# A change to a kernel

A Trainium2 kernel in raw Bass. Each change is traced through the code before it is run; then its result is given, and at the end why.

## The inputs

From the reference program:

~~~python
D_MODEL = 1024
BATCH = 1
SEQ = 512
DEPTH = 1
D_MIX = D_MODEL
CONV_CH = D_MIX // 2
CONV_WIDTH = 31
FOX_HEADS = 8
FOX_HEAD_DIM = 64
FOX_WIDTH = FOX_HEADS * FOX_HEAD_DIM
Q_BLOCK = 128
N_MEM = 256
MEM_HEADS = 4
MEM_HEAD_DIM = 128
MEM_INNER = MEM_HEADS * MEM_HEAD_DIM
D_FF = 4 * D_MODEL
EPS = 1e-6
NEG_INF = -1e30
IN_COLS = 2 * CONV_CH + 3 * FOX_WIDTH + FOX_HEADS
DEPTH_2 = 2
CHUNK = 64
N_EVEN = (DEPTH_2 + 1) // 2
N_ODD = DEPTH_2 // 2
RMS_EPS = 1e-6
DIFF_HEADS = 4
DIFF_HEAD_DIM = 64
DIFF_V_DIM = 2 * DIFF_HEAD_DIM
DIFF_WIDTH = DIFF_HEADS * DIFF_V_DIM
POOL_WINDOWS = (2, 4, 8, 16)
POOL_GROUPS = len(POOL_WINDOWS)
POOL_WIDTH = D_MODEL // 2
POOL_GROUP_DIM = POOL_WIDTH // POOL_GROUPS
AB_IN_WIDTH = 3 * DIFF_WIDTH + POOL_WIDTH
AB_OUT_IN = DIFF_WIDTH + POOL_WIDTH
GLA_HEADS = 4
GLA_KEY_DIM = D_MODEL // 2
GLA_VAL_DIM = D_MODEL
GLA_HK = GLA_KEY_DIM // GLA_HEADS
GLA_HV = GLA_VAL_DIM // GLA_HEADS
GLA_GATE_RANK = 16
GLA_GATE_TEMP = 16.0
def setup_inputs(seed=0):
    out = dict(first_inputs(seed))
    for name, value in second_inputs(seed + 1).items():
        if name != "x":
            out[name + "_2"] = value
    return out
def setup_inputs(seed=0):
    import zlib
    import numpy as np
    out = dict(_drawn_inputs(seed))
    spreads = {}
    factors = {'conv_ln_b': 3.274,
     'norm_mix_2': 3.688,
     'norm_ffn_2': 3.549,
     'norm_final_2': 2.826,
     'ab_lambda_2': 8.0,
     'ab_subln_2': 8.0,
     'gla_b_gk_2': 2.965,
     'gla_norm_2': 8.0}
    for name, (base, spread) in spreads.items():
        noise = np.random.default_rng([zlib.crc32(name.encode()), seed]).standard_normal(out[name].shape)
        drawn = base * np.exp(spread * noise) if base else spread * noise
        out[name] = jnp.asarray(drawn.astype(out[name].dtype))
    for name, factor in factors.items():
        out[name] = (out[name] * factor).astype(out[name].dtype)
    return out
~~~

## The kernel

This version passes the check below. Parts that the changes do not touch are left out, as marked.

~~~python
import itertools
from contextlib import ExitStack
import concourse.bass as bass
from concourse import mybir
P = 128
D = 1024
KT = D // P
S = 512
TT = S // P
NMEM = 256
EPS = 1e-6
F32 = mybir.dt.float32
F32R = mybir.dt.float32r
BF16 = mybir.dt.bfloat16
U8 = mybir.dt.uint8
ALU = mybir.AluOpType
ACT = mybir.ActivationFunctionType
AX = mybir.AxisListType
VEC_LAYOUT = [("mix_pre", 8), ("mix_post", 8), ("mem_pre", 8), ("mem_post", 8), ("memkv", 8),
# ... lines 20 to 26 stand in the diff
    VEC[_n] = _at
    _at += _c
NVEC = _at
CONV_W = 31
PAD = CONV_W - 1
UW = S + PAD
NQ = 73
# ... lines 34 to 37 left out
def each(stages, kind, n):
    return [(f"{p}_{kind}", n) for p in stages]
# ... lines 40 to 46 left out
DIF_T, DIF_O, DIF_F = 4, (5, 6), 7
U_BANKS = (7, 6, 7, 7)
U_READ = {2: 0, 3: 1, 5: 2, 8: 3}
U_DOUBLE = 3
CK_BANKS = (5, 0, 1, 2)
Z_BANKS = (3, 4, 6, 7)
E_BANKS = (5, 2)
# ... lines 54 to 59 stand in the diff
LN_STAT = (6, 8)
LN_XC = 6
LN_SQ = 6
LN_RSQRT = 8
LN_NORM = 8
LN_GATE = 9
ACT_SCALED = 6
FAMILIES = {
# ... lines 68 to 86 left out
    "pv": [("fox_pv", 16), ("mem_pv", 16), ("dif_pv", 16)],
    "high": [("mem_high", 4), ("sub_high", 4), ("gla_high", 8)],
    "low": [("u_low", 4), ("mem_low", 4), ("sub_low", 4), ("gla_low", 8)],
    "read": [("m1_ga_read", 8), ("m1_q_read", 4), ("m1_k_read", 4), ("m1_mk_read", 2),
             ("m2_q_read", 4), ("b_bq_read", 4), ("b_bk_read", 4), ("c_cq_read", 4),
             ("c_ck_read", 4), ("c_cg_read", 8)],
    "quad": [("ga_quad", 3), ("v_quad", 3), ("mv_quad", 1), ("out_quad", 3), ("mq_quad", 3), ("m3_quad", 3),
# ... lines 94 to 102 stand in the diff
    "ln1": [("sg_ln1", 4), ("ff_ln1", 1), ("su_ln1", 4), ("cz_ln1", 4), ("cs_ln1", 8)],
    "elem": [("sg_arg", 4), ("ln_xc", 4), ("ln_norm", 4), ("dif_ocopy", 4),
             ("cz_log", 4), ("cs_arg", 8)],
    "gate": [("sg_done", 4), ("su_done", 4), ("cs_done", 8)],
}
for _kind in ("ln", "rb"):
    FAMILIES[_kind] = [("m1_" + _kind, 1), ("mm_" + _kind, 2)] + each(
# ... lines 110 to 123 left out
def build(nc, xT, memT, wstream, vecs, w_f, w_gk, gk_up, pool_w, bands, ident_d, masks_bf, gla_masks, out):
    ctx = ExitStack()
    with ctx:
        def sb(name, shape, dt=F32):
            return ctx.enter_context(nc.sbuf_tensor(name, shape, dt))
        sems = {}
        def sem(name):
            name = SHARED[name][0] if name in SHARED else name
            if name not in sems:
                sems[name] = ctx.enter_context(nc.semaphore(name))
            return sems[name]
        def nth(name, n):
            return n + SHARED[name][1] if name in SHARED else n
        X = sb("X", [P, KT, S])
        AH = sb("AH", [P, KT, S], F32R)
        AL = sb("AL", [P, KT, S], F32R)
        HH = sb("HH", [P, KT, S], F32R)
        HL = sb("HL", [P, KT, S], F32R)
        RAW = sb("RAW", [P, 4, 1024])
        WH = sb("WH", [P, 4, KT, P], F32R)
        WL = sb("WL", [P, 4, KT, P], F32R)
        Y = sb("Y", [P, KT, S])
        MIX = sb("MIX", [P, 20, S])
        TMP = sb("TMP", [P, 8, S])
        RB = sb("RB", [P, S])
        IDENT = sb("IDENT", [P, P])
        ONES = sb("ONES", [P, P])
# ... lines 151 to 157 stand in the diff
        VC = sb("VC", [P, NVEC])
        ST = sb("ST", [P, 16])
        MAXI = sb("MAXI", [P, 8])
        SUMI = sb("SUMI", [P, 8])
        RC = sb("RC", [P, 4])
        B = [ctx.enter_context(nc.psum_tensor(f"bank{i}", [P, S], F32)) for i in range(8)]
        Yf = Y[:].rearrange("p t n -> p (t n)")
        SUM = TMP[:, 6, :]
        def vec(name, i=0, n=1, parts=P):
            return VC[0:parts, VEC[name] + i:VEC[name] + i + n]
        def f32(ap):
            return ap.bitcast(F32)
# ... lines 170 to 180 left out
        def _(sp):
            sp.dma_start(RAW[:, 0, 0:S], wstream[0, 0, 0][:, 0:S]).then_inc(sem("raw_half"), 16)
            sp.dma_start(X[:, 0, :], xT[:, 0, :]).then_inc(sem("x_first"), 16)
            sp.dma_start(RAW[:, 0, S:2 * S], wstream[0, 0, 0][:, S:2 * S]).then_inc(sem("raw_first0"), 16)
            sp.dma_start(X[:, 1, :], xT[:, 1, :]).then_inc(sem("x_in0"), 16)
            for u in range(1, 4):
                sp.dma_start(RAW[:, u, :], wstream[0, u // 2, u % 2]).then_inc(sem(f"raw_first{u}"), 16)
                sp.dma_start(X[:, 2 * u:2 * u + 2, :], xT[:, 2 * u:2 * u + 2, :]).then_inc(sem(f"x_in{u}"), 16)
# ... lines 189 to 198 left out
        def _(pool):
# ... lines 200 to 203 left out
            def split(i, first):
                for s in range(4):
# ... lines 206 to 218 left out
                    nc.gpsimd.tensor_tensor(
                        WL[:, s, :, :].rearrange("p k n -> p (k n)"), RAW[:, s, :],
                        f32(WH[:, s, :, :].rearrange("p k n -> p (k n)")), ALU.subtract
# ... lines 222 to 224 left out
            for half, (landed, high, ready) in enumerate([("raw_half", "w_half", "half_split"), ("raw_first0", "w_high", "raw_split0")]):
# ... lines 226 to 231 left out
                nc.gpsimd.tensor_tensor(wl, raw, f32(wh), ALU.subtract).then_inc(sem(ready), 1)
# ... lines 233 to 239 left out
        MK = MIX[:, 16:18, :].rearrange("p t (h n) -> p (t h) n", n=NMEM)
# ... lines 241 to 269 left out
        def _(pe):
# ... lines 271 to 344 left out
            def stat(p, cols=False, bank=7):
                pe.wait_ge(sem(f"{p}_sum"), nth(f"{p}_sum", 7 if p in POST_SQ else 6))
                mm(B[bank][:], ONES[:], SUM, start=True, stop=True).then_inc(sem(f"{p}_stat"), 1)
                if cols:
                    for t in range(TT):
                        last = mm(B[6][:, t:t + 1], SUM[:, t * P:(t + 1) * P], ONES[:, 0:1],
                                  start=True, stop=True)
                    last.then_inc(sem(f"{p}_statc"), 1)
            def post_stat(p):
                pe.wait_ge(sem(f"{p}_ysum"), nth(f"{p}_ysum", 7))
                mm(B[7][:], ONES[:], SUM, start=True, stop=False)
                pe.wait_ge(sem(f"{p}_ysq"), nth(f"{p}_ysq", 8))
                mm(B[7][:], ONES[:], TMP[:, 5, :], start=False, stop=True).then_inc(sem(f"{p}_ystat"), 1)
            def attention(p, scores, values, o_place, ready=None):
# ... lines 359 to 361 left out
                for i in range(n_steps + LAG + 1):
# ... lines 363 to 382 left out
                    if 0 <= j < n_steps:
                        h, qt, kl = a["steps"][j]
                        tile = j // a["per_tile"]
                        if j % a["per_tile"] == 0 and tile >= 2:
                            pe.wait_ge(sem(a["ofree"]), nth(a["ofree"], tile - 1))
                        pe.wait_ge(sem(f"{p}_tcopy"), nth(f"{p}_tcopy", j + 1))
                        o = o_place(h, qt, B[a["ob"][tile % 2]])
                        for kb in range(kl // P):
# ... lines 391 to 412 stand in the diff
                    pe.wait_ge(sem("mm_sum"), nth("mm_sum", 5))
                elif j >= 2:
                    pe.wait_ge(sem("m1_q_read"), nth("m1_q_read", j - 1))
                unit(B[1 + j][:], a_high, a_low, n=U0["k"] + j)
            pe.wait_ge(sem("m1_q_read"), nth("m1_q_read", 3))
            mm(B[5][:, 0:NMEM], ONES[:], TMP[:, 4, 0:NMEM], start=True, stop=True).then_inc(sem("mm_stat"), 1)
            for t in range(2):
                last = mm(B[5][:, NMEM + t:NMEM + t + 1], TMP[:, 4, t * P:(t + 1) * P], ONES[:, 0:1],
                          start=True, stop=True)
            last.then_inc(sem("mm_stat"), 1)
# ... lines 423 to 428 left out
            def mem_projections():
                for j in range(4):
# ... lines 431 to 435 left out
                    o = B[3][:, (j % 2) * NMEM:(j % 2 + 1) * NMEM]
# ... lines 437 to 469 left out
            def out_first():
# ... lines 471 to 473 left out
                for k in range(4):
# ... lines 475 to 477 left out
                    for j in range(3):
                        wh = WH[:, k // 2, 4 * (k % 2) + j, :]
                        wl = WL[:, k // 2, 4 * (k % 2) + j, :]
                        mm(B[OUT_BANKS[j]][:], wh, AH[:, k, :], start=(k == 0), stop=False)
                        mm(B[OUT_BANKS[j]][:], wh, AL[:, k, :], start=False, stop=False)
                        mm(B[OUT_BANKS[j]][:], wl, AH[:, k, :], start=False, stop=False)
# ... lines 484 to 504 left out
            for i in range(len(fox) + 3):
# ... lines 506 to 525 left out
                if i == LN_STAT[0]:
                    pe.wait_ge(sem("ln_sum"), nth("ln_sum", 1))
                    mm(B[7][:], ONES[:], TMP[:, 3, :], start=True, stop=True).then_inc(sem("ln_stat"), 1)
                if i == LN_STAT[1]:
                    pe.wait_ge(sem("ln_sum"), nth("ln_sum", 2))
                    mm(B[7][:], ONES[:], TMP[:, 3, :], start=True, stop=True).then_inc(sem("ln_stat"), 1)
# ... lines 532 to 588 left out
            for j in range(4):
                s = j
                pe.wait_ge(sem(f"raw_split{s}"), nth(f"raw_split{s}", U0["mo"] // 4 + 1))
                for half in range(2):
# ... lines 593 to 602 left out
                    last.then_inc(sem("mo_half" if half == 0 else "unit_done"), 1)
# ... lines 604 to 610 left out
            def fin_stat(half):
                pe.wait_ge(sem("tail_sum"), nth("tail_sum", half + 1))
                mm(B[TAIL_STAT[half]][:, HALVES[half]], ONES[:], SUM[:, HALVES[half]], start=True, stop=True).then_inc(sem("tail_stat"), 1)
# ... lines 614 to 668 left out
            pe.wait_ge(sem("lam_prod"), nth("lam_prod", 1))
            pe.wait_ge(sem("b_rc"), nth("b_rc", 1))
            mm(B[6][:, 0:2], ONES[0:64, :], ST[0:64, 8:10], start=True, stop=True).then_inc(sem("lam_sum"), 1)
# ... lines 672 to 709 left out
                    pe.wait_ge(sem("pool_r"), nth("pool_r", g + 1))
# ... lines 711 to 775 left out
            pe.wait_ge(sem("c_wgk"), nth("c_wgk", 1))
# ... lines 777 to 949 left out
        def _(act):
# ... lines 951 to 954 left out
                nc.scalar.activation(buf, src, ACT.Ln, scale=1.0 / n, bias=vec("eps")).then_inc(sem(f"{p}_ln"), 1)
# ... lines 956 to 973 left out
                nc.scalar.activation(RC[:, 0:n], B[bank][:, 0:n], ACT.Ln, scale=1.0 / D, bias=vec("eps")).then_inc(sem(f"{p}_lnc"), 1)
# ... lines 975 to 1025 left out
                nc.scalar.activation(AH[:, t, :], X[:, t, :], ACT.Copy, scale=vec("mix_pre", t)).then_inc(sem("m1_ah"), 1)
                if t >= 2:
                    act.wait_ge(sem("m1_al"), nth("m1_al", t - 1))
                nc.scalar.activation(B[4 + t % 2][:], X[:, t, :], ACT.Copy, scale=vec("mix_pre", t)).then_inc(sem("m1_xg"), 1)
# ... lines 1030 to 1037 left out
            act.wait_ge(sem("gk_clear"), nth("gk_clear", 1))
            for g in range(4):
                act.dma_start(GT[32 * g:32 * g + 16, 1, :], gk_up).then_inc(sem("gkup_in"), 16)
# ... lines 1041 to 1044 left out
                act.wait_ge(sem("m1_ga_read"), nth("m1_ga_read", j + 1 if j < 2 else j + 3))
# ... lines 1046 to 1064 left out
                    act.wait_ge(sem("m1_ga_read"), nth("m1_ga_read", 8))
                elif t == 2:
                    act.wait_ge(sem("m1_f_z"), nth("m1_f_z", 1))
# ... lines 1068 to 1070 left out
            act.wait_ge(sem("m1_f_z"), nth("m1_f_z", 2))
# ... lines 1072 to 1082 left out
            act.wait_ge(sem("mm_stat"), nth("mm_stat", 2))
            nc.scalar.activation(TMP[:, 4, NMEM:S], B[5][:, 0:NMEM], ACT.Ln, scale=1.0 / D, bias=vec("eps")).then_inc(sem("mm_ln"), 1)
            nc.scalar.activation(ST[:, 0:2], B[5][:, NMEM:NMEM + 2], ACT.Ln, scale=1.0 / D, bias=vec("eps")).then_inc(sem("mm_ln"), 1)
# ... lines 1086 to 1168 left out
                  else act.wait_ge(sem("mo_half"), nth("mo_half", t // 2 + 1)), lambda t: B[t % 4])
# ... lines 1170 to 1205 left out
            act.wait_ge(sem("lam_sum"), nth("lam_sum", 1))
# ... lines 1207 to 1213 left out
            def pool_out(g):
# ... lines 1215 to 1217 left out
                nc.scalar.activation(Y[:, 6, :], B[DIF_F][:], ACT.Copy, scale=vec("pool_scale", g)).then_inc(sem("pool_hi"), 1)
# ... lines 1219 to 1223 left out
            def head_rsqrt(h):
                o = B[DIF_O[h % 2]][:]
                act.wait_ge(sem("sub_stat"), nth("sub_stat", h + 1))
                nc.scalar.activation(o, o, ACT.Ln, scale=1.0 / P, bias=vec("eps")).then_inc(sem("sub_ln"), 1)
# ... lines 1228 to 1315 left out
            def gate(j):
# ... lines 1317 to 1319 left out
                nc.scalar.activation(GT[:, j % 2, :], GT[:, j % 2, :], ACT.Exp).then_inc(sem("cs_done"), 1)
# ... lines 1321 to 1329 left out
            for h in range(4):
# ... lines 1331 to 1336 left out
                nc.scalar.activation(GT[:, 2, :], B[3][:], ACT.Square).then_inc(sem("gla_osq"), 1)
                nc.scalar.activation(GT[:, 3, :], B[4][:], ACT.Square).then_inc(sem("gla_osq"), 1)
                act.wait_ge(sem("gla_ostat"), nth("gla_ostat", h + 1))
                nc.scalar.activation(B[5][:], B[5][:], ACT.Ln, scale=1.0 / 256, bias=vec("eps")).then_inc(sem("gla_oln"), 1)
# ... lines 1341 to 1350 left out
            for t in range(KT - 2):
                act.wait_ge(sem("f1_x"), nth("f1_x", t + 1))
                nc.scalar.activation(Y[:, t, :], X[:, t, :], ACT.Square).then_inc(sem("fin_xsq"), 1)
            def tail_square(n):
                t, c = KT - 2 + n % 2, HALVES[n // 2]
                act.wait_ge(sem("tail_x"), nth("tail_x", n + 1))
                nc.scalar.activation(Y[:, t, c], X[:, t, c], ACT.Square).then_inc(sem("tail_sq"), 1)
            def tail_rsqrt(half):
                o = B[TAIL_STAT[half]][:, HALVES[half]]
                act.wait_ge(sem("tail_stat"), nth("tail_stat", half + 1))
                nc.scalar.activation(o, o, ACT.Ln, scale=1.0 / D, bias=vec("eps")).then_inc(sem("tail_ln"), 1)
# ... lines 1362 to 1370 left out
        def _(dve):
            v = nc.vector
            count = {}
            def done(ins, name):
                count[name] = count.get(name, 0) + 1
                return count[name]
            def own(ins, name):
                dve.wait_ge(sem(name), nth(name, done(ins, name)))
            def low(p, t, gain):
                dve.wait_ge(sem(f"{p}_ah"), nth(f"{p}_ah", t + 1))
                done(v.scalar_tensor_tensor(out=AL[:, t, :], in0=X[:, t, :], scalar=vec(gain, t),
                                            in1=f32(AH[:, t, :]), op0=ALU.mult, op1=ALU.subtract).then_inc(sem(f"{p}_al"), 1), f"{p}_al")
            def square_sum(p, t):
                if t == 3:
                    dve.wait_ge(sem(f"{p}_xsq"), nth(f"{p}_xsq", 4))
                    own(v.tensor_tensor(Y[:, 0:2, :], Y[:, 0:2, :], Y[:, 2:4, :], ALU.add).then_inc(sem(f"{p}_sum"), 1), f"{p}_sum")
                    done(v.tensor_tensor(SUM, Y[:, 0, :], Y[:, 1, :], ALU.add).then_inc(sem(f"{p}_sum"), 1), f"{p}_sum")
                elif t > 3:
                    dve.wait_ge(sem(f"{p}_xsq"), nth(f"{p}_xsq", t + 1))
                    dve.wait_ge(sem(f"{p}_sum"), nth(f"{p}_sum", t - 2))
                    own(v.tensor_tensor(SUM, SUM, Y[:, t, :], ALU.add).then_inc(sem(f"{p}_sum"), 1), f"{p}_sum")
            def read_rows(first, j, bank, name, dst, scale=1.0, rb=RB[:], in_quad=None):
# ... lines 1393 to 1396 left out
                if scale == 1.0:
                    ins = v.tensor_tensor(dst, bank, rb, ALU.mult)
                else:
                    ins = v.scalar_tensor_tensor(out=dst, in0=bank, scalar=scale, in1=rb, op0=ALU.mult, op1=ALU.mult)
                return done(ins.then_inc(sem(name), 1), name)
            def maxima(p, i):
# ... lines 1403 to 1405 left out
                for s in range(a["subs"]):
# ... lines 1407 to 1410 left out
                    done(v.tensor_reduce(MAXI[:, n % 8:n % 8 + 1], B[a["sbanks"][(i % rot) * a["subs"] + s]][:, 0:kl],
                                         AX.X, ALU.max, negate=True).then_inc(sem(f"{p}_max"), 1), f"{p}_max")
            def probabilities(p, i):
# ... lines 1414 to 1418 left out
                own(v.reciprocal(SUMI[:, n % 8:n % 8 + subs], SUMI[:, n % 8:n % 8 + subs]).then_inc(sem("dve_step"), 1), "dve_step")
# ... lines 1420 to 1422 left out
                else:
                    p1 = TMP[:, (i % 3) * subs + 1, 0:kl]
                    own(v.tensor_scalar(p1, p1, SUMI[:, n % 8 + 1:n % 8 + 2], ST[:, 12:13], ALU.mult, ALU.mult).then_inc(sem(f"{p}_recip"), 1), f"{p}_recip")
                    done(v.scalar_tensor_tensor(out=p0, in0=p0, scalar=SUMI[:, n % 8:n % 8 + 1], in1=p1,
                                                op0=ALU.mult, op1=ALU.subtract).then_inc(sem(f"{p}_probs"), 1), f"{p}_probs")
# ... lines 1428 to 1434 left out
                    if each:
                        each(i)
            def split_out(p, m, base):
                dve.wait_ge(sem(f"{p}_high"), nth(f"{p}_high", m + 1))
                done(v.tensor_tensor(HL[:, base + m, :], B[ATT[p]["ob"][m % 2]][:], f32(HH[:, base + m, :]),
                                     ALU.subtract).then_inc(sem(f"{p}_low"), 1), f"{p}_low")
            def sigmoid_arg(dst, src, buf):
# ... lines 1442 to 1448 stand in the diff
                own(v.tensor_tensor(SUM, SUM, B[POST_SQ["m1"][t % 2]][:], ALU.add).then_inc(sem("m1_sum"), 1), "m1_sum")
            for t in range(KT):
                dve.wait_ge(sem("m1_xg"), nth("m1_xg", t + 1))
                done(v.tensor_tensor(AL[:, t, :], B[4 + t % 2][:], f32(AH[:, t, :]), ALU.subtract).then_inc(sem("m1_al"), 1), "m1_al")
                if t >= 2:
# ... lines 1454 to 1461 stand in the diff
                for c in range(0, 4, 2):
                    for j in range(CONV_W):
                        for cc in (c, c + 1):
                            w = vec("conv_w", cc * CONV_W + j)
                            acc = B[6 + cc % 2][:]
                            if count.get("conv", 0) >= 2:
                                dve.wait_ge(sem("conv"), nth("conv", count["conv"] - 1))
                            if j == 0:
                                ins = v.tensor_scalar(acc, U[:, cc, 0:S], w, vec("conv_b", cc), ALU.mult, ALU.add)
                            else:
                                ins = v.scalar_tensor_tensor(out=SG[:, cc, :] if j == CONV_W - 1 else acc, in0=U[:, cc, j:j + S],
                                                             scalar=w, in1=acc, op0=ALU.mult, op1=ALU.add)
# ... lines 1474 to 1476 left out
            def conv(n):
                for _ in range(n):
                    next(taps, None)
            def read_ga(p, dst):
                return read_rows(U0["ga"], p, B[p if p < 4 else (4 + p - 4) % 6][:], "m1_ga_read", dst, in_quad="ga_quad")
# ... lines 1482 to 1484 left out
            def value_scaled(j):
# ... lines 1486 to 1491 left out
                own(v.tensor_tensor(o, o, RB[:], ALU.mult).then_inc(sem("dve_step"), 1), "dve_step")
            def gated(j):
                p = (2, 3, 6, 7)[j]
                dve.wait_ge(sem("sg_done"), nth("sg_done", j + 1))
                done(v.tensor_tensor(U[:, j, PAD:UW], B[p if p < 4 else p - 6][:], SG[:, j, :], ALU.mult).then_inc(sem("m1_ga_read"), 1), "m1_ga_read")
# ... lines 1497 to 1504 left out
            dve.wait_ge(sem("m1_ga_read"), nth("m1_ga_read", 4))
# ... lines 1506 to 1508 left out
            conv(4)
            gate_arg(2)
            read_ga(5, SG[:, 3, :])
            conv(4)
            gate_arg(3)
            for j in (2, 3):
# ... lines 1515 to 1530 stand in the diff
                dve.wait_ge(sem("mm_xsq"), nth("mm_xsq", 2))
                own(v.tensor_tensor(B[1][:], TMP[:, 0, :], B[1][:], ALU.add).then_inc(sem("mm_sum"), 1), "mm_sum")
                dve.wait_ge(sem("mm_xsq"), nth("mm_xsq", 3))
                own(v.tensor_tensor(TMP[:, 1, :], TMP[:, 1, :], B[2][:], ALU.add).then_inc(sem("mm_sum"), 1), "mm_sum")
                own(v.tensor_tensor(TMP[:, 0, 0:NMEM], TMP[:, 1, NMEM:S], B[1][:, NMEM:S], ALU.add).then_inc(sem("mm_sum"), 1), "mm_sum")
                own(v.tensor_tensor(B[1][:, 0:NMEM], TMP[:, 1, 0:NMEM], B[1][:, 0:NMEM], ALU.add).then_inc(sem("mm_sum"), 1), "mm_sum")
                done(v.tensor_tensor(TMP[:, 4, 0:NMEM], TMP[:, 0, 0:NMEM], B[1][:, 0:NMEM], ALU.add).then_inc(sem("mm_sum"), 1), "mm_sum")
            for j in range(4):
                read_rows(U0["q"], j, B[(3 + j) % 6][:], "m1_q_read", Q[:, j, :], scale=64 ** -0.5)
                if j == 0:
                    dve.wait_ge(sem("ff_ln1"), nth("ff_ln1", 1))
                    own(sigmoid_arg(TMP[0:8, 7, :], TMP[0:8, 7, :], TMP[0:8, 6, :]).then_inc(sem("dve_step"), 1), "dve_step")
                    own(v.tensor_tensor_scan(out=CUM, data0=ONES[0:8, 0:1].to_broadcast([8, S]), data1=TMP[0:8, 7, :],
                                             initial=0.0, op0=ALU.mult, op1=ALU.subtract).then_inc(sem("cum"), 1), "cum")
                if j == 1:
                    dve.wait_ge(sem("cum_high"), nth("cum_high", 1))
                    done(v.tensor_tensor(TMP[0:8, 7, :], CUM, CUM3[0:8, :], ALU.subtract).then_inc(sem("cum_rest"), 1), "cum_rest")
                if j == 2:
                    dve.wait_ge(sem("cum_mid0"), nth("cum_mid0", 1))
                    done(v.tensor_tensor(CUM3[64:72, :], TMP[0:8, 7, :], CMID[:], ALU.subtract).then_inc(sem("cum_low"), 1), "cum_low")
# ... lines 1551 to 1557 left out
            def read_mk(j):
                dve.wait_ge(sem("mm_rb"), nth("mm_rb", 1))
                dve.wait_ge(sem("unit_done"), nth("unit_done", U0["mk"] + 2 * j + 2))
                done(v.tensor_tensor(MK[:, 2 * j:2 * j + 2, :], B[3][:].rearrange("p (h n) -> p h n", n=NMEM),
                                     TMP[:, 4, NMEM:S].unsqueeze(1).to_broadcast([P, 2, NMEM]), ALU.mult).then_inc(sem("m1_mk_read"), 1), "m1_mk_read")
            def conv_tail(i):
                if i == LN_SUM[0]:
                    conv(4 * CONV_W)
                    dve.wait_ge(sem("conv"), nth("conv", 4 * CONV_W))
                    own(v.tensor_tensor(YTAIL, SG[:, 0:2, :], SG[:, 2:4, :], ALU.add).then_inc(sem("dve_step"), 1), "dve_step")
                    done(v.tensor_tensor(TMP[:, 3, :], YTAIL[:, 0, :], YTAIL[:, 1, :], ALU.add).then_inc(sem("ln_sum"), 1), "ln_sum")
                if i == LN_XC:
                    dve.wait_ge(sem("ln_stat"), nth("ln_stat", 1))
                    for c in range(4):
                        done(v.scalar_tensor_tensor(out=SG[:, c, :], in0=B[7][:], scalar=-1.0 / (4 * P), in1=SG[:, c, :],
                                                    op0=ALU.mult, op1=ALU.add).then_inc(sem("ln_xc"), 1), "ln_xc")
                if i == LN_SUM[1]:
                    dve.wait_ge(sem("ln_sq"), nth("ln_sq", 4))
                    own(v.tensor_tensor(Y[:, 0:2, :], Y[:, 0:2, :], Y[:, 2:4, :], ALU.add).then_inc(sem("dve_step"), 1), "dve_step")
                    done(v.tensor_tensor(TMP[:, 3, :], Y[:, 0, :], Y[:, 1, :], ALU.add).then_inc(sem("ln_sum"), 1), "ln_sum")
                c = 2 * (i - LN_NORM)
                if 0 <= c < 4:
# ... lines 1580 to 1582 left out
                    for cc in (c, c + 1):
                        dve.wait_ge(sem("ln_norm"), nth("ln_norm", cc + 1))
                        done(v.tensor_scalar(SG[:, cc, :], SG[:, cc, :], vec("ln_g", cc), vec("ln_b", cc),
                                             ALU.mult, ALU.add).then_inc(sem("ln_aff"), 1), "ln_aff")
            def conv_gate(i):
# ... lines 1588 to 1592 left out
                if 0 <= c < 4:
                    dve.wait_ge(sem("su_done"), nth("su_done", c + 1))
                    u = B[6 + c % 2][:]
                    own(v.tensor_tensor(u, SG[:, c, :], u, ALU.mult).then_inc(sem("u_done"), 1), "u_done")
                    own(v.tensor_scalar(AH[:, c, :], u, 1.0, 1.0, ALU.mult, ALU.mult).then_inc(sem("u_high"), 1), "u_high")
                    done(v.tensor_tensor(AL[:, c, :], u, f32(AH[:, c, :]), ALU.subtract).then_inc(sem("u_low"), 1), "u_low")
            def fox_split(m):
                dve.wait_ge(sem("fox_high"), nth("fox_high", m + 1))
                done(v.tensor_tensor(HL[:, 4 + m, :], B[FOX_O][:], f32(HH[:, 4 + m, :]),
                                     ALU.subtract).then_inc(sem("fox_low"), 1), "fox_low")
            fox = fox_steps()
            for i in range(len(fox) + 4):
                if i < len(fox):
                    for half in range(2):
# ... lines 1607 to 1610 left out
                        done(v.tensor_reduce(MAXI[:, n % 8:n % 8 + 1], B[FOX_S[n % 3]][:, 0:fox[i][2]],
                                             AX.X, ALU.max, negate=True).then_inc(sem("fox_max"), 1), "fox_max")
# ... lines 1613 to 1621 left out
                if ACT_SCALED < i <= len(fox):
# ... lines 1623 to 1625 left out
                    own(v.reciprocal(SUMI[:, n:n + 2], SUMI[:, n:n + 2]).then_inc(sem("dve_step"), 1), "dve_step")
# ... lines 1627 to 1641 left out
            def y_sum(p):
                for t in range(KT - 1):
                    dve.wait_ge(sem(f"{p}_ysq"), nth(f"{p}_ysq", t + 1))
                    if t == 0:
                        own(v.tensor_copy(SUM, TMP[:, 4, :]).then_inc(sem(f"{p}_ysum"), 1), f"{p}_ysum")
                    else:
                        own(v.tensor_tensor(SUM, SUM, TMP[:, 4 + t % 2, :], ALU.add).then_inc(sem(f"{p}_ysum"), 1), f"{p}_ysum")
            def x_update(p, q, gain):
                o = B[POST_T[q]][:]
                def scaled(t):
                    return done(v.tensor_tensor(o, Y[:, t, :], B[7][:], ALU.mult).then_inc(sem("dve_step"), 1), "dve_step")
                def add_square(t):
                    dve.wait_ge(sem(f"{q}_xsq"), nth(f"{q}_xsq", t + 1))
                    own(v.tensor_tensor(SUM, SUM, B[POST_SQ[q][t % 2]][:], ALU.add).then_inc(sem(f"{q}_sum"), 1), f"{q}_sum")
                dve.wait_ge(sem(f"{p}y_rb"), nth(f"{p}y_rb", 1))
                n = scaled(0)
                for t in range(KT):
                    dve.wait_ge(sem("dve_step"), nth("dve_step", n))
                    done(v.tensor_tensor(X[:, t, :], X[:, t, :], o, ALU.add).then_inc(sem(f"{p}_x"), 1), f"{p}_x")
# ... lines 1661 to 1677 left out
            def tail_x(p, n):
# ... lines 1679 to 1684 left out
                own(v.tensor_tensor(o, Y[:, t, c], o, ALU.add).then_inc(sem("tail_step"), 1), "tail_step")
                own(v.tensor_tensor(o, o, RB[:, c], ALU.mult).then_inc(sem("tail_step"), 1), "tail_step")
                done(v.tensor_tensor(X[:, t, c], X[:, t, c], o, ALU.add).then_inc(sem("tail_x"), 1), "tail_x")
            def tail_sum(half):
                c = HALVES[half]
                dve.wait_ge(sem("tail_sq"), nth("tail_sq", 2 * half + 1))
                own(v.tensor_tensor(SUM[:, c], SUM[:, c], Y[:, KT - 2, c], ALU.add).then_inc(sem("tail_step"), 1), "tail_step")
                dve.wait_ge(sem("tail_sq"), nth("tail_sq", 2 * half + 2))
                done(v.tensor_tensor(SUM[:, c], SUM[:, c], Y[:, KT - 1, c], ALU.add).then_inc(sem("tail_sum"), 1), "tail_sum")
# ... lines 1694 to 1699 left out
            def mlp(p, name, q=None, gain=None, post=False, tail=False):
                own(v.memset(Y[:], 0.0).then_inc(sem("dve_step"), 1), "dve_step")
                def up(i):
                    for j in range(KT):
# ... lines 1704 to 1708 left out
                        v.tensor_tensor(HL[:, j, :], TMP[:, 4 + j % 2, :], f32(HH[:, j, :]),
                                        ALU.subtract).then_inc(sem(f"{p}_hlow"), 1)
                def down(i):
                    for j in range(KT):
                        dve.wait_ge(sem("unit_done"), nth("unit_done", U0[name] + 16 * i + 8 + j + 1))
                        v.tensor_tensor(Y[:, j, :], Y[:, j, :], B[4 + j % 2][:],
                                        ALU.add).then_inc(sem(f"{p}_yread"), 1)
# ... lines 1716 to 1722 left out
                for j in range(KT - 2 if tail else KT):
# ... lines 1724 to 1726 left out
                    if post and j == KT - 1:
                        o = B[4 + j % 2][:]
                        v.tensor_tensor(o, Y[:, j, :], o, ALU.add).then_inc(sem(f"{p}_yread"), 1)
                        dve.wait_ge(sem(f"{p}_yread"), nth(f"{p}_yread", 8 * i + j + 1))
                        done(v.tensor_tensor(o, o, RB[:], ALU.mult).then_inc(sem(f"{p}_ys"), 1), f"{p}_ys")
                        continue
                    v.tensor_tensor(Y[:, j, :], Y[:, j, :], B[4 + j % 2][:], ALU.add).then_inc(sem(f"{p}_yread"), 1)
                    dve.wait_ge(sem(f"{p}_yread"), nth(f"{p}_yread", 8 * i + j + 1))
                    n = done(v.tensor_tensor(Y[:, j, :], Y[:, j, :], RB[:], ALU.mult).then_inc(sem(f"{p}_ys"), 1), f"{p}_ys")
# ... lines 1736 to 1738 left out
                    else:
                        dve.wait_ge(sem(f"{p}_ys"), nth(f"{p}_ys", n))
                        done(v.tensor_tensor(X[:, j, :], X[:, j, :], Y[:, j, :], ALU.add).then_inc(sem(f"{p}_x"), 1), f"{p}_x")
# ... lines 1742 to 1774 left out
            done(v.tensor_tensor(ST[0:64, 8:10], vec("lam", 0, 2, 64), vec("lam", 2, 2, 64), ALU.mult).then_inc(sem("lam_prod"), 1), "lam_prod")
            done(v.tensor_scalar(ST[:, 13:14], vec("subln"), 0.8, None, ALU.mult).then_inc(sem("dve_step"), 1), "dve_step")
            dve.wait_ge(sem("lam_exp"), nth("lam_exp", 1))
            own(v.tensor_tensor(ST[:, 12:13], ST[:, 10:11], ST[:, 11:12], ALU.subtract).then_inc(sem("dve_step"), 1), "dve_step")
            own(v.tensor_scalar(ST[:, 12:13], ST[:, 12:13], 0.2, None, ALU.add).then_inc(sem("dve_step"), 1), "dve_step")
            def pool_rows(g):
# ... lines 1781 to 1783 left out
                done(v.tensor_copy(Y[:, 5, :], B[DIF_F][:]).then_inc(sem("pool_r"), 1), "pool_r")
            def pool_split(g):
                dve.wait_ge(sem("pool_hi"), nth("pool_hi", 2 * g + 2))
                done(v.tensor_tensor(HL[:, g, :], Y[:, 6, :], f32(HH[:, g, :]), ALU.subtract).then_inc(sem("pool_low"), 1), "pool_low")
# ... lines 1788 to 1795 left out
            def head_split(h):
                dve.wait_ge(sem("sub_high"), nth("sub_high", h + 1))
                done(v.tensor_tensor(HL[:, 4 + h, :], SG[:, h, :], f32(HH[:, 4 + h, :]), ALU.subtract).then_inc(sem("sub_low"), 1), "sub_low")
# ... lines 1799 to 1813 left out
            def x_add(p, name, q, gain, banks=(0, 1, 2, 3, 4, 5, 0, 1)):
                for t in range(KT):
# ... lines 1816 to 1819 left out
                    done(v.tensor_tensor(X[:, t, :], X[:, t, :], B[banks[t]][:], ALU.add).then_inc(sem(f"{p}_x"), 1), f"{p}_x")
# ... lines 1821 to 1826 left out
            own(v.memset(WGK, 0.0).then_inc(sem("dve_step"), 1), "dve_step")
            done(v.tensor_tensor(WGK[:, :, 0:16], GT[:, 0, 0:128].rearrange("p (k n) -> p k n", n=16),
                                 vec("mix2_1", 0, KT).unsqueeze(2).to_broadcast([P, KT, 16]), ALU.mult).then_inc(sem("c_wgk"), 1), "c_wgk")
# ... lines 1830 to 1834 left out
            own(v.memset(TMP[:, 5, :], 1.0).then_inc(sem("dve_step"), 1), "dve_step")
            own(v.memset(TMP[:, 5, 0:S:P], 0.0).then_inc(sem("dve_step"), 1), "dve_step")
            dve.wait_ge(sem("gkup_in"), nth("gkup_in", 16 * 4))
            dve.wait_ge(sem("c_gk_done"), nth("c_gk_done", 1))
            done(v.tensor_tensor(GT[:, 2, :], B[4][:], RB[:], ALU.mult).then_inc(sem("c_gk_read"), 1), "c_gk_read")
            def logit(h):
                dve.wait_ge(sem("c_z_done"), nth("c_z_done", h + 1))
                done(v.tensor_scalar(BC[:, h, :], B[Z_BANKS[h]][:], vec("b_gk", h), None, ALU.add).then_inc(sem("c_z_read"), 1), "c_z_read")
            def cumulate(h):
                dve.wait_ge(sem("cz_ln1"), nth("cz_ln1", h + 1))
                own(sigmoid_arg(BC[:, h, :], BC[:, h, :], TMP[:, 0, :]).then_inc(sem("cz_log"), 1), "cz_log")
                done(v.tensor_tensor_scan(out=BC[:, h, :], data0=TMP[:, 5, :], data1=BC[:, h, :], initial=0.0,
                                          op0=ALU.mult, op1=ALU.add).then_inc(sem("gla_b"), 1), "gla_b")
# ... lines 1848 to 1861 left out
            def level_diff(n):
# ... lines 1863 to 1869 left out
                done(v.tensor_tensor(TMP[:, n % 2, :].rearrange("p (b w) -> p b w", w=2 * s), bp,
                                     b[:, :, s - 1:s].to_broadcast([P, S // (2 * s), 2 * s]), ALU.subtract).then_inc(sem("gla_d"), 1), "gla_d")
# ... lines 1872 to 1914 left out
            def silu_gate(j):
                dve.wait_ge(sem("cs_ln1"), nth("cs_ln1", j + 1))
                own(sigmoid_arg(GT[:, j % 2, :], Y[:, j, :], GT[:, j % 2, :]).then_inc(sem("cs_arg"), 1), "cs_arg")
                dve.wait_ge(sem("cs_done"), nth("cs_done", j + 1))
                done(v.tensor_tensor(Y[:, j, :], Y[:, j, :], GT[:, j % 2, :], ALU.mult).then_inc(sem("cs_end"), 1), "cs_end")
# ... lines 1920 to 1923 left out
            for h in range(4):
# ... lines 1925 to 1929 left out
                own(v.tensor_copy(states[0], upd[0]).then_inc(sem("gla_st"), 1), "gla_st")
                for c in (1, 2):
                    own(v.scalar_tensor_tensor(out=states[c], in0=states[c - 1], scalar=EL[:, h, c:c + 1],
                                               in1=upd[c], op0=ALU.mult, op1=ALU.add).then_inc(sem("gla_st"), 1), "gla_st")
# ... lines 1934 to 1938 left out
                done(v.tensor_tensor(GT[:, 2, :], GT[:, 2, :], GT[:, 3, :], ALU.add).then_inc(sem("gla_ss"), 1), "gla_ss")
                dve.wait_ge(sem("cs_end"), nth("cs_end", 2 * h + 2))
                for vt in range(2):
                    t = 2 * h + vt
                    done(v.scalar_tensor_tensor(out=Y[:, t, :], in0=B[3 + vt][:], scalar=vec("gla_norm", t),
# ... lines 1944 to 1951 left out
                for vt in range(2):
                    t = 2 * h + vt
                    dve.wait_ge(sem("gla_high"), nth("gla_high", t + 1))
                    done(v.tensor_tensor(HL[:, t, :], Y[:, t, :], f32(HH[:, t, :]), ALU.subtract).then_inc(sem("gla_low"), 1), "gla_low")
# ... lines 1956 to 1960 left out
def kernel(**inputs):
    import numpy as np
    import concourse.bacc as bacc
    from concourse.bass_utils import run_bass_kernel_spmd as run
    g = {k: np.asarray(v) for k, v in inputs.items()}
# ... lines 1966 to 1973 left out
    def quad_first(w):
        return np.concatenate([quads(w[:, 0:S]), units(w[:, S:])])
# ... lines 1976 to 1981 left out
    stream = [quads(np.concatenate([w_in[:, 512:768], w_in[:, 0:256]], 1)), units(w_in[:, 768:1024]),
# ... lines 1983 to 1987 left out
    stream += [quads(ab[:, 0:512]), units(ab[:, 512:1024]), quads(ab[:, 1024:1536]), quads(ab[:, 1536:2048]),
               quad_first(np.concatenate([g["ab_w_out_2"][0][512:], g["ab_w_out_2"][0][:512]]))] + ffn(g["ffn_w1_2"][0], g["ffn_w2_2"][0])
    stream += [quads(gla[:, 0:512]), units(gla[:, 512:1024]), quads(gla[:, 1024:2048]), units(gla[:, 2048:3072]),
               quad_first(g["gla_w_out_2"][0])] + ffn(g["ffn_w1_2"][1], g["ffn_w2_2"][1])
    wstream = np.concatenate(stream).reshape(NQ, 2, 2, P, KT * P)
    def col(v):
        return v.reshape(-1, P).T
    vecs = np.zeros((P, NVEC), np.float32)
    def put(name, v):
        vecs[0:v.shape[0], VEC[name]:VEC[name] + v.shape[1]] = v
    for name, src in [("mix_pre", g["norm_mix_pre"][0]), ("mix_post", g["norm_mix_post"][0]),
# ... lines 1999 to 2002 left out
                      ("ffn2_1", g["norm_ffn_2"][1]), ("final", g["norm_final_2"]),
                      ("conv_b", g["conv_b"][0]), ("ln_g", g["conv_ln_g"][0]), ("ln_b", g["conv_ln_b"][0]),
                      ("subln", g["ab_subln_2"][0]), ("pool_scale", g["pool_scale_2"][0]),
                      ("b_gk", g["gla_b_gk_2"][0]), ("gla_norm", g["gla_norm_2"][0])]:
        put(name, col(src))
    put("conv_w", g["conv_w"][0].reshape(CONV_W, 4, P).transpose(2, 1, 0).reshape(P, 4 * CONV_W))
# ... lines 2009 to 2014 stand in the diff
    for h in range(8):
        masks[[h, 32 + h, 64 + h], 3 + h] = 1
    masks[:, 0] = np.eye(P)
    masks[:, 1] = np.where(i[None, :] <= i[:, None], 0, neg)
    masks[:, 2] = np.where(i[None, :] // 64 <= i[:, None] // 64, 0, neg)
    gm = np.zeros((P, 8, P), np.float32)
    gm[:, 0] = np.eye(P)
    for l, s in enumerate(LEVELS):
        j, q = i[:, None], i[None, :]
        q = q[:, np.arange(P) % (2 * s) >= s]
        gm[:, l + 1, 0:P // 2] = (j // (2 * s) == q // (2 * s)) & (j % (2 * s) < s)
    j, q = i[:, None], i[None, :]
    bands = np.zeros((P, 4, 3, P), np.float32)
    for w in range(4):
        n = 2 << w
        near = (j <= q) & (j > q - n)
        bands[:, w, 0] = near / np.minimum(q + 1, n) - np.eye(P)
        bands[:, w, 1] = near / n - np.eye(P)
        bands[:, w, 2] = (j > q - n + P) / n
    bf = mybir.dt.np(BF16)
    arrays = {
        "xT": g["x"][0].T.reshape(KT, P, S).transpose(1, 0, 2),
        "memT": g["mem"][0].T.reshape(KT, P, NMEM).transpose(1, 0, 2),
# ... lines 2038 to 2044 left out
        "ident": np.eye(P, dtype=np.float32),
        "masks": masks.astype(bf),
        "gla_masks": gm.astype(np.uint8),
# ... lines 2048 to 2050 left out
    for name, a in arrays.items():
        a = np.ascontiguousarray(a)
# ... lines 2053 to 2057 left out
    got = np.asarray(r.results[0]["out"])
    return got.transpose(1, 0, 2).reshape(D, S).T.reshape(1, S, D)
~~~

## The check

Each version is built for the chip and then run in the instruction-level simulator with its race detector on. The run must end, and the outputs must be finite and agree with the reference within bounds. A version can fail by a data race, a semaphore race, a deadlock, NaN or inf, wrong values, a read of memory that it has not written, or a refusal by the build. The simulator fills memory that was never written with NaN and refuses most reads of bytes that still belong to an earlier tile.

## Change 1, to the kernel above

~~~diff
--- before.py
+++ after.py
@@ -20,7 +20,7 @@
               ("mlp_pre", 8), ("mlp_post", 8), ("mix2_0", 8), ("mix2_1", 8), ("ffn2_0", 8),
               ("ffn2_1", 8), ("final", 8), ("conv_w", 4 * 31), ("conv_b", 4), ("ln_g", 4),
               ("ln_b", 4), ("b_forget", 1), ("subln", 1), ("pool_scale", 4), ("b_gk", 4),
-              ("gla_norm", 8), ("lam", 4), ("eps", 1)]
+              ("gla_norm", 8), ("lam", 4), ("eps", 1), ("fsum", 8)]
 VEC = {}
 _at = 0
 for _n, _c in VEC_LAYOUT:
@@ -54,6 +54,7 @@
 COUT_BANKS = (6, 7, 0, 1, 2, 3, 4, 5)
 VALUES_AHEAD = 2
 TAPS = 6
+OPENING = 10
 MK_READ = (2, 6)
 MV_READ = (10, 14)
 LN_SUM = (5, 7)
@@ -94,9 +95,9 @@
              ("bq_quad", 3), ("bv_quad", 3), ("bu_quad", 3), ("bout_quad", 3), ("f0_quad", 3), ("cq_quad", 3), ("cv0_quad", 3),
              ("cv1_quad", 3), ("cout_quad", 3), ("f1_quad", 3)],
     "v_read": [("m1_v_read", 4), ("m1_mv_read", 2), ("b_v_read", 4), ("b_u_read", 4), ("c_v_read", 8)],
-    "small": [("m1_f_done", 1), ("mm_stat", 2), ("ln_stat", 2), ("mo_half", 4), ("lam_sum", 1),
+    "small": [("m1_f_done", 1), ("m1_f_sum", 1), ("mm_stat", 2), ("ln_stat", 2), ("mo_half", 4), ("lam_sum", 1),
               ("sub_stat", 4), ("c_gk_done", 1), ("c_z_done", 4)],
-    "prep": [("m1_wf", 2), ("m1_f_z", 2), ("lam_prod", 1), ("pool_r", 4), ("c_wgk", 1),
+    "prep": [("m1_wf", 1), ("m1_f_z", 2), ("lam_prod", 1), ("pool_r", 4), ("c_wgk", 1),
              ("c_gk_read", 1)],
     "spabs": [("sg_spabs", 4), ("ff_spabs", 1), ("su_spabs", 4), ("cz_spabs", 4), ("cs_spabs", 8)],
     "spexp": [("sg_spexp", 4), ("ff_spexp", 1), ("su_spexp", 4), ("cz_spexp", 4), ("cs_spexp", 8)],
@@ -151,7 +152,7 @@
         BF = sb("BF", [P, 11, P], BF16)
         CUM3 = sb("CUM3", [72, S], BF16)
         CMID = sb("CMID", [8, S], BF16)
-        WF = sb("WF", [P, 2, 240], F32R)
+        WF = sb("WF", [P, KT, 32])
         GT = sb("GT", [P, 4, S])
         EL = sb("EL", [P, 4, 8])
         GM = sb("GM", [P, 8, P], U8)
@@ -391,22 +392,29 @@
                             last = mm(o, values(h, kb), TMP[:, 6 + j % 2, kb * P:(kb + 1) * P],
                                       start=(kb == 0), stop=(kb == kl // P - 1))
                         last.then_inc(sem(f"{p}_pv"), 1)
+            pe.wait_ge(sem("ones"), nth("ones", 1))
+            for _ in range(OPENING):
+                mm(B[3][:, 0:P], ONES[:], ONES[:], start=True, stop=True)
             quad(U0["ga"], B[0:4], a_high, a_low, "ga_quad", tiles_ready("m1_al"), None, tiles_ready("m1_ah"))
-            pe.wait_ge(sem("ones"), nth("ones", 1))
             stat("m1", cols=True)
             for j in range(4):
                 if j >= 2:
                     pe.wait_ge(sem("m1_ga_read"), nth("m1_ga_read", j - 1))
                 unit(B[(4 + j) % 6][:], a_high, a_low, n=U0["ga"] + 4 + j)
-            pe.wait_ge(sem("m1_wf"), nth("m1_wf", 2))
+            pe.wait_ge(sem("m1_wf"), nth("m1_wf", 1))
             pe.wait_ge(sem("m1_ga_read"), nth("m1_ga_read", 3))
             for k in range(KT):
-                mm(B[2][:], WF[:, 0, 8 * k:8 * k + P], AH[:, k, :], start=(k == 0), stop=False)
-                mm(B[2][:], WF[:, 0, 8 * k:8 * k + P], AL[:, k, :], start=False, stop=False)
-                last = mm(B[2][:], WF[:, 1, 8 * k:8 * k + P], AH[:, k, :], start=False, stop=(k == KT - 1))
+                g = k % 4
+                last = mm(B[2][32 * g:32 * g + 32, :], WF[:, k, :], X[:, k, :], start=(k < 4), stop=(k >= 4))
             last.then_inc(sem("m1_f_done"), 1)
             for j in range(4):
                 pe.wait_ge(sem("m1_ga_read"), nth("m1_ga_read", 4 + j))
+                if j == 2:
+                    pe.wait_ge(sem("m1_ga_read"), nth("m1_ga_read", 7))
+                    pe.wait_ge(sem("m1_f_z"), nth("m1_f_z", 1))
+                    mm(B[0][0:8, :], VC[:, VEC["fsum"]:VEC["fsum"] + 8], TMP[:, 7, :], start=True, stop=True).then_inc(sem("m1_f_sum"), 1)
+                if j == 3:
+                    pe.wait_ge(sem("m1_f_z"), nth("m1_f_z", 2))
                 unit(B[(3 + j) % 6][:], a_high, a_low, n=U0["q"] + j)
             for j in range(4):
                 if j == 0:
@@ -1442,7 +1450,7 @@
                 return v.scalar_tensor_tensor(out=dst, in0=src, scalar=0.0, in1=buf, op0=ALU.min, op1=ALU.subtract)
             done(v.memset(ONES[:], 1.0).then_inc(sem("ones"), 1), "ones")
             done(v.memset(GT[:, 1, :], 0.0).then_inc(sem("gk_clear"), 1), "gk_clear")
-            own(v.memset(f32(WF[:]), 0.0).then_inc(sem("dve_step"), 1), "dve_step")
+            own(v.memset(WF[:], 0.0).then_inc(sem("dve_step"), 1), "dve_step")
             dve.wait_ge(sem("vec_in"), nth("vec_in", 16))
             def first_square(t):
                 dve.wait_ge(sem("m1_xsq"), nth("m1_xsq", t + 1))
@@ -1454,8 +1462,8 @@
                     first_square(t - 1)
             first_square(KT - 1)
             dve.wait_ge(sem("wf_in"), nth("wf_in", 16))
-            own(v.tensor_scalar(WF[:, 0, 0:64], TMP[:, 7, 0:64], 1.0, 1.0, ALU.mult, ALU.mult).then_inc(sem("m1_wf"), 1), "m1_wf")
-            done(v.tensor_tensor(WF[:, 1, 0:64], TMP[:, 7, 0:64], f32(WF[:, 0, 0:64]), ALU.subtract).then_inc(sem("m1_wf"), 1), "m1_wf")
+            own(v.tensor_tensor(WF[:, :, 0:8], TMP[:, 7, 0:64].rearrange("p (k n) -> p k n", n=8),
+                                vec("mix_pre", 0, KT).unsqueeze(2).to_broadcast([P, KT, 8]), ALU.mult).then_inc(sem("m1_wf"), 1), "m1_wf")
             done(v.memset(U[:, :, 0:PAD], 0.0).then_inc(sem("dve_step"), 1), "dve_step")
             dve.wait_ge(sem("m1_rb"), nth("m1_rb", 1))
             def conv_taps():
@@ -1515,16 +1523,19 @@
                 value_scaled(j)
                 conv(4)
                 gated(j)
+                if j == 2:
+                    dve.wait_ge(sem("m1_f_done"), nth("m1_f_done", 1))
+                    own(v.tensor_tensor(TMP[:, 7, :], B[2][:], RB[:], ALU.mult).then_inc(sem("m1_f_z"), 1), "m1_f_z")
             dve.wait_ge(sem("m1_ga_read"), nth("m1_ga_read", 8))
             conv(4)
-            dve.wait_ge(sem("m1_f_done"), nth("m1_f_done", 1))
-            own(v.tensor_tensor(TMP[0:8, 7, :], B[2][0:8, :], RB[0:8, :], ALU.mult).then_inc(sem("m1_f_z"), 1), "m1_f_z")
-            own(v.tensor_scalar(TMP[0:8, 7, :], TMP[0:8, 7, :], vec("b_forget", parts=8), None, ALU.add).then_inc(sem("m1_f_z"), 1), "m1_f_z")
             done(v.memset(CUM3[:], 0.0).then_inc(sem("dve_step"), 1), "dve_step")
             for t in range(KT):
                 dve.wait_ge(sem("mm_ah"), nth("mm_ah", t + 1))
                 dve.wait_ge(sem("mm_copy"), nth("mm_copy", 2 * (t // 2) + 2))
                 done(v.tensor_tensor(ML[:, t, :], mem_bank(t), f32(MH[:, t, :]), ALU.subtract).then_inc(sem("mm_al"), 1), "mm_al")
+                if t == 1:
+                    dve.wait_ge(sem("m1_f_sum"), nth("m1_f_sum", 1))
+                    own(v.tensor_scalar(TMP[0:8, 7, :], B[0][0:8, :], vec("b_forget", parts=8), None, ALU.add).then_inc(sem("m1_f_z"), 1), "m1_f_z")
                 if t in (3, 5):
                     conv(2)
             def mem_sum():
@@ -2009,6 +2020,7 @@
     put("b_forget", g["b_forget"][0].reshape(8, 1))
     put("lam", g["ab_lambda_2"][0][[0, 2, 1, 3]].T)
     put("eps", np.full((P, 1), EPS, np.float32))
+    put("fsum", (np.arange(P)[:, None] % 32 == np.arange(8)[None, :]).astype(np.float32))
     i = np.arange(P)
     neg = np.float32(-1e30)
     masks = np.zeros((P, 11, P), np.float32)
~~~

### Trace

1. Hunks in order.
- VEC_LAYOUT gains ("fsum", 8), so NVEC, VC and vecs grow by 8 columns.
- OPENING = 10 is added.
- FAMILIES: "small" gains m1_f_sum (1) after m1_f_done; "prep" cuts m1_wf from 2 to 1.
- WF goes from [P,2,240] F32R to [P,KT,32] fp32.
- PE: the ones wait moves up; ten matmuls go into B[3][:,0:P]; the forget projection becomes eight fp32 matmuls into four quadrants of B[2]; a summing matmul goes into B[0][0:8] inside the q loop, with new waits at j=2 and j=3.
- DVE: the WF memset and product change; m1_f_z 1 becomes a full [128,512] write to TMP[:,7] after gated(2); m1_f_z 2 moves into the ML loop at t=1 and reads B[0].
- Host: fsum is filled.

2. Space. WF falls from 1920 to 1024 bytes per partition and VC grows by 32, so the total shrinks. No sum is needed.

3. Opening matmuls. Operands are ONES, fp32 [128,128], written by DVE's memset with .then_inc(sem("ones"), 1). PE now waits for it before the first use, and that wait also covers stat("m1"). Could another engine be in B[3]? ACT's m1_xg uses B[4 + t % 2], the squares use POST_SQ["m1"] (values unprinted), and quad owns B[0:4] from the moment the first tiles are ready, while later squares are still being made; a square bank in 0..3 would already clash with quad. The following quad starts its own groups on B[3], and the Trainium skill's PSUM page says PSUM writes of matmuls land in issue order. Closed.

4. WF production. v.memset(WF[:], 0.0) is owned through dve_step. The product writes WF[:, :, 0:8] from TMP[:,7,0:64], viewed as [P,8,8], times mix_pre [P,8] broadcast. That is 64 elements on each side, after wf_in 16 and vec_in 16. Columns 8..31 stay zero, so every byte of the [128,32] stationary operand is written. The WGK product already uses the same broadcast form. The old maths was (x*gain) @ w; the new maths is x @ (gain*w), which is equal. Whether an unprinted line still views WF with its old shape (WGK's definition is left out) cannot be decided.

5. Forget matmuls. For k=0, g=0: B[2][0:32], start. For k=3, g=3: B[2][96:128], start. For k=4, g=0: start False, stop True. For k=7, g=3: stop. Does a start in one quadrant clear another's bits? The Trainium skill's PSUM page gives the zero region as the bank times the quadrants written, and calls groups in different quadrants independent. k=4 therefore adds to k=0's sum. Each has K=128 and M=32, so these are column tiles at 0/32/64/96, which the TensorE page lists as legal, and no two differ in row tile. N=512 fp32 fills exactly one bank. X[:, k] is fp32 like WF. It landed before ACT's m1_xsq 8, which DVE awaited in first_square(KT-1) ahead of m1_wf, and PE waits on m1_wf 1. X is next written by the post-mix update, far later. B[2] is freed by m1_ga_read 3, the same wait as before.

6. Shared semaphores. In "prep", DVE increments m1_wf once, then m1_f_z twice, then lam_prod. The count matches the table, so the offsets are 0, 1 and 3. In "small", PE issues m1_f_done, then m1_f_sum in the q loop, then mm_stat after the k loop. The table order matches issue order on one engine, and later offsets shift through nth. PE's m1_wf wait now asks for 1. Each value can only be met by one increment.

7. m1_f_z 1. DVE waits on m1_f_done 1, then multiplies B[2][:] (all 128 rows written by step 5) by RB into TMP[:,7]. One PSUM input is legal. Could f_done depend on this point? PE needs ga_read 3, already given by the first gate pair, plus the ga units whose banks need reads 1 and 2. No cycle. TMP 7 formerly held w_f, read by the same DVE before m1_wf's own wait. Could it hold a gate buffer of ACT for j=3? In sigmoid_arg the buffer is an input, and gate_arg(3) comes before this loop on DVE; gated(3) then reads SG[:, 3]. The buffer names are left out, so this rests on sigmoid_arg. Rows 0:8 of TMP 7 were already overwritten shortly after gated(3), so memory data kept there is unlikely.

8. Summing matmul. ga_read counting from the bank waits: unit banks 4,5,0,1; reads 5 and 6 free banks 4 and 5, gated(2) is 7 (bank 0), gated(3) is 8 (bank 1). At q j=2 PE waits for 7 and m1_f_z 1, so B[0] is read out and TMP 7 is complete. lhsT is VC[:, fsum], [128,8]; fsum[p, n] = (p % 32 == n), picking rows 32g+n for n in 0..7. The output is the sum over g of the four partials, times RB, which is the old row value. VC landed before DVE's vec_in wait, which precedes m1_wf.

9. m1_f_z 2. At t=1 DVE waits on m1_f_sum 1, reads B[0][0:8], adds b_forget and writes TMP[0:8,7]. PE's read of TMP 7 has finished by that wait. At q j=3 the unit writes B[3+3 mod 6] = B[0] after m1_f_z 2, so the read is protected. Do memory copies touch B[0]? ACT waits for ga_read 8 first and m1_f_z 1 at t=2, which points to banks 1 and 2; in the passing code q j=3 wrote B[0] with only ga_read 7, leaving no room for a memory tile there.

10. Deadlock around steps 7 to 9. PE at j=2 needs DVE past gated(2) and f_z 1; those need sg_done 3 and f_done, nothing from q. DVE at t=1 needs f_sum, plus mm_ah 2 and mm_copy 2. ACT reaches mm_copy 2 after ga_read 8; its m1_f_z 1 wait at t=2 is met earlier than before, and its m1_f_z 2 wait stands outside the t loop. Could ACT stall at t=2 or later in a way that holds t=1? No: tiles 0 and 1 come first. PE at j=3 needs f_z 2, which needs only tiles 0, 1 and PE's own earlier f_sum. The chain runs forward. q0 and q1 use banks 3 and 4 under ga_read 4 and 5, and are followed by f_sum.

11. Later readers. ACT's softplus on TMP[0:8,7] starts at m1_f_z 2, the final value. DVE waits on ff_ln1 1 only behind the q_read of j=0, after the ML loop. The removed DVE lines carried the two m1_f_z increments, both replaced, and the f_done wait, kept.

12. Weighing. No fault was found in the printed lines. The riskiest new access is B[0][0:8], written between gated(2)'s read and q unit 3; it is closed by the ga_read 7 wait before it and the m1_f_z 2 wait at j=3. Residual doubt lies in unprinted uses of TMP 7 and WF. The forecast is a pass.

Verdict before the run: it passes the check (chance of passing: 82 in 100).

### Result

The version passed the check. It also gave the right result on a Trainium2 chip.

## Why change 1 passed

A near version failed with a data race:

~~~text
RaceCondition: Single-core race (core 0)
WRITE(GT) without proper synchronization with prior op READ(GT) which is PE instruction #5, but this WRITE is only synchronized with PE instructions through #0. The current op is SDMA packets on HWDGE queue of Activation (qActDynamicHW) engines 0,1,2,3,4,5,6,7,8,9,10,11,12,13,14,15 (#6 on engine 0).
Prior Instruction I-188 :  PE Matmult out=[dt.float32@bank3_set:[[512, 128], [1, 256]]] in=[dt.float32@GT_set+512:[[2048, 128], [1, 256]], dt.float32@ONES_set:[[128, 128], [1, 128]]] start_tensor_calc=True stop_tensor_calc=True tile_size=(128, 128) tile_position=(0, 0) 
[cut]
~~~

From that version to this one:

~~~diff
--- before.py
+++ after.py
@@ -55,5 +55,5 @@
 VALUES_AHEAD = 2
 TAPS = 6
-OPENING = 5
+OPENING = 10
 MK_READ = (2, 6)
 MV_READ = (10, 14)
@@ -394,7 +394,6 @@
                         last.then_inc(sem(f"{p}_pv"), 1)
             pe.wait_ge(sem("ones"), nth("ones", 1))
-            pe.wait_ge(sem("gk_clear"), nth("gk_clear", 1))
             for _ in range(OPENING):
-                mm(B[3][:, 0:NMEM], ONES[:], GT[:, 1, 0:NMEM], start=True, stop=True)
+                mm(B[3][:, 0:P], ONES[:], ONES[:], start=True, stop=True)
             quad(U0["ga"], B[0:4], a_high, a_low, "ga_quad", tiles_ready("m1_al"), None, tiles_ready("m1_ah"))
             stat("m1", cols=True)
~~~

The ten opening matmuls, `mm(B[3][:, 0:P], ONES[:], ONES[:], ...)`, could most easily have broken the kernel. PE runs them early, and nothing it posts there tells another engine that their operand has been read. They hold because both operands are `ONES`: one printed memset writes it, `pe.wait_ge(sem("ones"), nth("ones", 1))` stands before the first read, and no printed line writes it again. The message shows what that operand choice avoids.

The near version streamed `GT[:, 1, 0:NMEM]`. Its `gk_clear` wait ordered PE after the clearing memset only. ACT waits for that same `gk_clear` and then issues `act.dma_start(GT[32 * g:32 * g + 16, 1, :], gk_up)`, with no printed wait on PE. The message names that pair: a PE Matmult reading `GT_set+512` (slot 1, 256 columns, output `bank3_set`) and an Activation-queue DMA writing GT, synchronized with PE "through #0" only, while the reader is #5. The rule comes from the message and code: a write must be ordered after another engine's earlier readers of the same bytes, and a semaphore shared with them for the first write does not order it.

For the forget projection, `B[0][0:8, :]` is guarded by the `m1_ga_read` 7 wait before the summing matmul and the `m1_f_z` 2 wait before q unit 3. The PSUM page makes groups in different quadrants of `B[2]` independent.

The trace in hindsight. Steps 5, 6 and 8 to 10 carry the forecast, and their counts recompute: reads 7 and 8 are banks 0 and 1, q units 0 to 3 use banks 3, 4, 5, 0, and `m1_wf` and `m1_f_z` start at offsets 0 and 1. Step 3 closed the first write and B[3], but did not ask whether `ONES` is written again after PE's read, which is the question on which the near version failed. Step 3 on `POST_SQ`, step 7 ("memory data kept there is unlikely") and step 9 ("points to banks 1 and 2") rested on left-out lines. The pass settles those doubts for the simulator, as well as unseen uses of the old WF shape; the chip's result was also right.

To carry over. When early warm-up matmuls are added that signal no one, check each operand for its next writer as well as its first: a wait on the clearing memset does not order a later DMA into the same buffer behind the matmul's read.
